# A change to a kernel

A Trainium2 kernel in raw Bass. Each change is traced through the code before it is run; then its result is given, and at the end why.

## The inputs

From the reference program:

~~~python
D_MODEL = 1024
BATCH = 1
SEQ = 1024
DEPTH = 1
HEAD_DIM = 64
N_Q_HEADS = D_MODEL // HEAD_DIM
N_KV_HEADS = N_Q_HEADS // 4
GQA_GROUP = N_Q_HEADS // N_KV_HEADS
ATTN_WIDTH = N_Q_HEADS * HEAD_DIM
KV_WIDTH = N_KV_HEADS * HEAD_DIM
WINDOW = 128
BLOCK = 128
CONV_WIDTH = D_MODEL
CONV_K = 3
D_FF = -(-8 * D_MODEL // (3 * 256)) * 256
SPLIT_SIZES = (ATTN_WIDTH, KV_WIDTH, KV_WIDTH, CONV_WIDTH, CONV_WIDTH, CONV_WIDTH, D_MODEL, D_MODEL)
IN_WIDTH = sum(SPLIT_SIZES)
SPLIT_POINTS = np.cumsum(SPLIT_SIZES)[:-1].tolist()
ALPHA = (2.0 * DEPTH) ** 0.25
BETA = (8.0 * DEPTH) ** -0.25
LN_EPS = 1e-5
NEG_INF = -1e30
kernel_name = "hybrid_shortconv_swa_sink_alibi_deepnorm"
_drawn_inputs = setup_inputs
def setup_inputs(seed: int = 0) -> dict:
    key = jax.random.key(seed)
    ks = jax.random.split(key, 13)
    f32 = jnp.float32
    x = jax.random.normal(ks[0], (BATCH, SEQ, D_MODEL), f32)
    w_in = jax.random.normal(ks[1], (DEPTH, D_MODEL, IN_WIDTH), f32) * D_MODEL ** -0.5
    conv_w = jax.random.normal(ks[2], (DEPTH, CONV_K, CONV_WIDTH), f32) * CONV_K ** -0.5
    attn_sinks = jax.random.normal(ks[3], (DEPTH, N_Q_HEADS), f32) * 0.5
    w_out = jax.random.normal(ks[4], (DEPTH, D_MODEL, D_MODEL), f32) * (D_MODEL ** -0.5 * BETA)
    ln1_g = 1.0 + 0.02 * jax.random.normal(ks[5], (DEPTH, D_MODEL), f32)
    ln1_b = 0.02 * jax.random.normal(ks[6], (DEPTH, D_MODEL), f32)
    w_gate = jax.random.normal(ks[7], (DEPTH, D_MODEL, D_FF), f32) * D_MODEL ** -0.5
    w_up = jax.random.normal(ks[8], (DEPTH, D_MODEL, D_FF), f32) * D_MODEL ** -0.5
    w_down = jax.random.normal(ks[9], (DEPTH, D_FF, D_MODEL), f32) * (D_FF ** -0.5 * BETA)
    ln2_g = 1.0 + 0.02 * jax.random.normal(ks[10], (DEPTH, D_MODEL), f32)
    ln2_b = 0.02 * jax.random.normal(ks[11], (DEPTH, D_MODEL), f32)
    return {"x": x, "w_in": w_in, "conv_w": conv_w, "attn_sinks": attn_sinks, "w_out": w_out,
            "ln1_g": ln1_g, "ln1_b": ln1_b, "w_gate": w_gate, "w_up": w_up, "w_down": w_down,
            "ln2_g": ln2_g, "ln2_b": ln2_b}
def setup_inputs(seed=0):
    import zlib
    import numpy as np
    out = dict(_drawn_inputs(seed))
    spreads = {}
    factors = {'attn_sinks': 7.906, 'ln2_g': 2.923, 'ln2_b': 2.83}
    for name, (base, spread) in spreads.items():
        noise = np.random.default_rng([zlib.crc32(name.encode()), seed]).standard_normal(out[name].shape)
        drawn = base * np.exp(spread * noise) if base else spread * noise
        out[name] = __import__('jax').numpy.asarray(drawn.astype(out[name].dtype))
    for name, factor in factors.items():
        out[name] = (out[name] * factor).astype(out[name].dtype)
    return out
~~~

## The kernel

This version passes the check below. Parts that the changes do not touch are left out, as marked.

~~~python
from contextlib import ExitStack
import numpy as np
import concourse.bass as bass
from concourse import mybir
F32 = mybir.dt.float32
F32R = mybir.dt.float32r
ALU = mybir.AluOpType
ACT = mybir.ActivationFunctionType
AX_X = mybir.AxisListType.X
P = 128
D = 1024
S = 1024
DT = D // P
HALF = 512
HD = 64
NQ, NKV = 16, 4
G = NQ // NKV
NB = S // P
DFF = 2816
FT = DFF // P
NG = FT // 2
# ... lines 22 to 24 left out
SCALE = HD ** -0.5
# ... lines 26 to 40 left out
def conv_step(c, name):
    return sum(max(conv_table(b).values()) for b in range(c)) + conv_table(c)[name]
CONV_STEPS = conv_step(NCP - 1, "taps1" if CONV_PAIRS[-1][0] == "cc" else "hid1")
HEAD_TILES = [(0, "q", 0), (0, "q", 1)]
for _k in range(NKV):
    HEAD_TILES += [(_k, "ga", 0), (_k, "ga", 1)] + ([(_k, "gc", 1), (_k, "cb", 1)] if _k in PLAIN else [])
    if _k < NKV - 1:
        HEAD_TILES += [(_k + 1, "q", 0), (_k + 1, "q", 1)]
IN_TILES = PRO_TILES + len(HEAD_TILES)
OUT_TILES = 2 * DT
UNITS = [(0, 0), (0, 1), (1, 0), (1, 1)]
for _k in range(NKV):
    _i = HEAD_TILES.index((_k, "ga", 0))
    UNITS += [(_i, 0), (_i + 1, 0), (_i, 1), (_i + 1, 1)]
    if _k in PLAIN:
        UNITS += [(_i + 2, 0), (_i + 2, 1), (_i + 3, 0), (_i + 3, 1)]
        _i += 2
    if _k < NKV - 1:
        UNITS += [(_i + 2, 0), (_i + 3, 0), (_i + 2, 1), (_i + 3, 1)]
PRE = 4
STEP = [12 if _k in PLAIN else 8 for _k in range(NKV)]
TURN_AT = [sum(8 * n for n in STEP[:_k]) for _k in range(NKV)]
def kind_count(u):
    return sum(HEAD_TILES[t][1] == HEAD_TILES[UNITS[u][0]][1] for t, _ in UNITS[:u + 1])
def last_unit(tile):
    return max(u for u, (t, _) in enumerate(UNITS) if t == tile)
def unit_end(u):
    return 8 * (u + 1 - PRE)
def block_at(b, later, later_of_short=None):
    k = b // NB
    return TURN_AT[k] + STEP[k] * (b % NB) + (later if STEP[k] == 12 else later_of_short or later)
LAST_TURN = TURN_AT[NKV - 1]
OUT_FROM = LAST_TURN + 64
def out_end(v):
    return OUT_FROM + 8 * (v + 1)
# ... lines 76 to 83 stand in the diff
    [(unit_end(last_unit(t - 2)) + 0.2, "weight", t) for t in range(2, len(HEAD_TILES))],
    [(unit_end(last_unit(len(HEAD_TILES) - 2 + v)) + 0.2, "out_weight", v) for v in range(2)],
# ... lines 86 to 93 stand in the diff
    [(LAST_TURN + 63.8, "mix_first", m) for m in (6, 7)],
    [(LAST_TURN + 99.5 + 0.1 * m, "mix_second", m) for m in range(4)],
    [(LAST_TURN + 105.4 + 0.1 * m, "mix_second", m) for m in (4, 5)],
    [(LAST_TURN + 112.4 + 0.1 * (m - 6), "mix_second", m) for m in (6, 7)])
DVE_STEPS = scheduled(
    [(unit_end(u) + (0.2 if HEAD_TILES[UNITS[u][0]][1] == "cb" else 0.9), "unit", u) for u in range(len(UNITS))
# ... lines 100 to 107 stand in the diff
    [(-27.5 + g / 4 if k == 0 else block_at(NB * k - 3 + g, 4.6, 4.1), f"bias{g}", k) for k in range(NKV)
     for g in range(2)],
    [(-27 if k == 0 else block_at(NB * k - 1, 8.5, 7.7), "sink", k) for k in range(NKV)],
    [(LAST_TURN + 14.8 + 4 * m, "mix_first", m) for m in range(6)],
    [(LAST_TURN + 64.6, "mix_first", m) for m in (6, 7)],
    [(LAST_TURN + 25.5 + 6 * m, "x_first", m) for m in range(6)],
    [(LAST_TURN + 114.5 + 0.1 * (m - 6), "x_first", m) for m in (6, 7)],
# ... lines 115 to 129 stand in the diff
PAIRS = 2 * (NG - 1)
FIRST_HIGH, SECOND_SUM, SECOND_LOW, THIRD_DIFF, FIRST_LOW, FIRST_SUM, FOURTH_DIFF = range(7)
U2, U3, UP0, GATE0, HID0, LOW0, UP1, PART1, SUM1, GATE1, HID1, LOW1 = range(1, 13)
STEPS_OF = 12
SOFT = 4
def turned(n, kb):
    return 0 if n == 0 else 2 * n - 1 + kb
NTURN = 2 * NB - 1
def build(nc, x, w_in, conv_w, sinks, w_out, ln1_g, ln1_b, w_gate, w_up, w_down, ln2_g, ln2_b, out):
    ctx = ExitStack()
    with ctx:
        def sem(name):
            return ctx.enter_context(nc.semaphore(name))
        def sb(stack, name, shape, dt=F32):
            return stack.enter_context(nc.sbuf_tensor(name, shape, dt))
# ... lines 145 to 150 left out
        ident = sb(ctx, "ident", [P, P])
        mean_of = sb(ctx, "mean_of", [P, P])
        cw = sb(ctx, "cw", [P, DT, 3])
        snk = sb(ctx, "snk", [P, NQ])
# ... lines 155 to 166 left out
        with ExitStack() as st:
# ... lines 168 to 174 left out
            vst = sb(st, "vst", [P, NKV, NB * HD])
            with ExitStack() as first:
                xs = sb(first, "xs", [P, NB, D])
# ... lines 178 to 180 left out
        with ExitStack() as st:
            tgc = sb(st, "tgc", [P, S])
            sb(st, "to_head", [P, 104])
            pt_hi = sb(st, "pt_hi", [P, 2, G * P], F32R)
            pt_lo = sb(st, "pt_lo", [P, 2, G * P], F32R)
            exps = sb(st, "exps", [P, G * 2 * P + 1])
            o_lo = sb(st, "o_lo", [HD, G * P])
            sb(st, "to_keys_too", [P, 120])
            sb(st, "under_keys", [P, 2 * S + NKV * NB * HD])
            vs_even = sb(st, "vs_even", [P, NB, 2 * HD], F32R)
            ks_hi_even = sb(st, "ks_hi_even", [P, S], F32R)
            ks_lo_even = sb(st, "ks_lo_even", [P, S], F32R)
            bias_even = sb(st, "bias_even", [P, G, 2 * P])
            q_st = sb(st, "q_st", [P, G, S], F32R)
            ks_hi = sb(st, "ks_hi", [P, S], F32R)
            ks_lo = sb(st, "ks_lo", [P, S], F32R)
            bias = sb(st, "bias", [P, G, 2 * P])
            sc = sb(st, "sc", [P, G, 2 * P + 1])
            sb(st, "to_values", [P, 120])
            vs = sb(st, "vs", [P, NB, 2 * HD], F32R)
            tga = sb(st, "tga", [P, 2, S])
            o_sum = sb(st, "o_sum", [P, 2, P])
            neg_m = sb(st, "neg_m", [P, G])
            rsum = sb(st, "rsum", [P, G])
            rden = sb(st, "rden", [P, G])
# ... lines 206 to 245 left out
        ps = ctx.enter_context(nc.psum_tensor("ps", [P, 8, HALF], F32))
        SCORE, TURN, OUT = 3, 5, 7
        def value_rows(k):
            return vs if k % 2 else vs_even
        def keys_of(k):
            return (ks_hi, ks_lo) if k % 2 else (ks_hi_even, ks_lo_even)
        def bias_of(k):
            return bias if k % 2 else bias_even
        prob = exps[:, 0:G * 2 * P].rearrange("p (g k) -> p g k", g=G)
        def prob_and_sink(g, lo):
            return exps[:, g * 2 * P + lo:(g + 1) * 2 * P + 1]
        scores_ps = ps[:, SCORE:SCORE + 2, :].rearrange("p b (g k) -> p (b g) k", k=2 * P)
        x_in = [sem(f"x_in{i}") for i in range(NB)]
        params_in = sem("params_in")
        w_in_s = [sem(f"w_landed{i}") for i in range(2)]
        tables = sem("tables")
# ... lines 262 to 266 left out
        share_s = sem("softmax_divided_on_act")
        xf_s, xf_hi_s, xf_lo_s = sem("x_form"), sem("x_form_hi"), sem("x_form_lo")
        c_in = [sem(f"conv_block_landed{i}") for i in range(4)]
        c_sum_s, c_ph, c_pl, c_prod = sem("conv_w_sum"), sem("conv_w_hi"), sem("conv_w_lo"), sem("conv_product")
        c_s1, c_tanh, c_pair = sem("conv_first_copied"), sem("conv_tanh"), sem("conv_pair_step")
        k_copied, v_copied, v_turned, v_kept = sem("k_copied"), sem("v_copied"), sem("v_turned"), sem("v_kept")
        prep_act, prep_dve = sem("head_prep_act"), sem("head_prep_dve")
# ... lines 274 to 276 left out
        scores_s, soft_s, exp_s = sem("scores_done"), sem("softmax_step"), sem("exp_done")
# ... lines 278 to 281 left out
        out_s, res_s = sem("out_unit_done"), sem("res_tile_done")
# ... lines 283 to 306 left out
        def blk(n):
            return slice(n * P, (n + 1) * P)
# ... lines 309 to 341 left out
        def block_raw(c):
            return raw[:, c // 2, 4 * (c % 2):4 * (c % 2) + 4]
        A11, A12, A21, A22 = range(4)
        def ring(w, n):
            return w[:, n % 4 // 2, 4 * (n % 2):4 * (n % 2) + 4]
        def wide(ap):
            return ap.rearrange("p t c -> p (t c)")
# ... lines 349 to 360 left out
        def x_right(i, t):
            if i in x_form:
                hi, lo = x_form[i]
# ... lines 364 to 373 left out
        def out_lo(v):
            lo = ffn_lo(out_slot(v))
# ... lines 376 to 379 left out
        MEAN, VAR, INV = 6, 7, 5
# ... lines 381 to 390 left out
        def _(sp):
# ... lines 392 to 473 left out
            last = (NG - 2) // 2
# ... lines 475 to 491 left out
        def _(pool):
# ... lines 493 to 525 left out
            def conv_weights(c):
                def landed(which):
                    pool.wait_ge(c_in[which], 16 * (c + 1))
                def low(j):
# ... lines 530 to 532 left out
                    if j in (FIRST_HIGH, SECOND_LOW, THIRD_DIFF, FIRST_LOW):
                        src = wide(src)
                    pool.tensor_tensor(wide(ring(w_lo, n)), src, fp(wide(ring(w_hi, n))),
                                       ALU.subtract).then_inc(c_pl, 1)
                landed(A21)
                landed(A22)
                pool.tensor_tensor(c_sum[:, 0], wide(block_raw(A21)), wide(block_raw(A22)), ALU.add).then_inc(c_sum_s, 1)
# ... lines 540 to 550 stand in the diff
                pool.tensor_tensor(c_sum[:, 1], wide(block_raw(A12)), c_sum[:, 1], ALU.subtract).then_inc(c_sum_s, 1)
                low(FIRST_SUM)
                low(FOURTH_DIFF)
# ... lines 554 to 562 left out
            def ffn_low_part(s):
                pool.wait_ge(fw_hi_s, s + 1)
                pool.tensor_tensor(ffn_lo(s), ffn_raw(s), fp(ffn_hi(s)), ALU.subtract).then_inc(fw_lo_s, 1)
            def channel_sum(q, m):
                if m == 0:
                    return
                pool.wait_ge(res_s, DT * q + m + 1)
                first = res[:, 0, half(q)] if m == 1 else acc[:]
# ... lines 571 to 619 left out
            def down_low_part(i, c, t, final=False):
                pool.wait_ge(wd_hi_s, i * 4 + (c + t + 1))
                lo, src, hi = wd_lo[:, t], raw_d[:], fp(wd_hi[:, t])
                if final:
                    lo, src, hi = even_odd(lo), as_pairs(src), even_odd(hi)
# ... lines 625 to 686 left out
        def _(act):
# ... lines 688 to 780 left out
            def head_unit(u):
# ... lines 782 to 785 left out
                if kind == "q":
                    if k:
                        act.wait_ge(scores_s, NB * (k - 1) + 4 * (h + 1))
                    for e in range(2):
                        rows = slice(e * HD, (e + 1) * HD)
                        act.activation(tokens(q_st[rows, 2 * j + e, half(h)]), bank[rows],
                                       ACT.Copy).then_inc(q_hi_s, 1)
                elif kind == "ga":
                    if k:
                        act.wait_ge(merge_s, 2 * (k - 1) + h + 1)
                    act.activation(tokens(tga[:, j, half(h)]), bank, ACT.Tanh, scale=0.5).then_inc(ga_s, 1)
                else:
                    if PLAIN.index(k):
                        act.wait_ge(conv_s, 4 * (PLAIN.index(k) - 1) + h + 1)
                    act.activation(tokens(tgc[:, half(h)]), bank, ACT.Tanh, scale=0.5).then_inc(gc_s, 1)
            def exponents(b):
                lo = P if b % NB == 0 else 0
                act.wait_ge(soft_s, SOFT * b + 2)
                for g in range(G):
                    if g:
                        act.wait_ge(exp_s, G * b + g)
                    act.activation(prob_and_sink(g, lo), sc[:, g, lo:], ACT.Exp, bias=neg_m[:, g:g + 1], scale=-1.0,
                                   accum_out=rsum[:, g:g + 1]).then_inc(exp_s, 1)
            def divide(b):
                lo = P if b % NB == 0 else 0
                act.wait_ge(soft_s, SOFT * b + 3)
                for g in (2, 3):
                    act.activation(prob[:, g, lo:], prob[:, g, lo:], ACT.Copy,
                                   scale=rden[:, g:g + 1]).then_inc(share_s, 1)
            def keys_high(k):
                if k == 0:
                    act.wait_ge(k_copied, 4)
                if k > 1:
                    act.wait_ge(scores_s, NB * (k - 1))
                rows = slice((k % 2) * HD, (k % 2 + 1) * HD)
                for to in range(2):
                    act.activation(keys_of(k)[0][to * HD:(to + 1) * HD], kst[rows, k // 2], ACT.Copy).then_inc(prep_act, 1)
            def value_rows_high(k):
# ... lines 824 to 827 left out
                act.activation(value_rows(k)[:, :, 0:HD], vst[:, k].rearrange("p (b d) -> p b d", b=NB),
                               ACT.Copy).then_inc(prep_act, 1)
            def probs_high(b):
                k, n = b // NB, b % NB
                for kb in range(1 if n == 0 else 0, 2):
                    act.wait_ge(turn_s, k * NTURN + (turned(n, kb) + 1))
                    act.activation(pt_hi[:, kb], ps[:, TURN + kb, :], ACT.Copy).then_inc(pt_hi_s, 1)
# ... lines 835 to 859 left out
            def norm_high(q, ms):
                for m in ms:
                    act.wait_ge(norm_s, 8 * q + m + 1)
                    act.activation(act_hi[:, m, half(q)], res[:, m, half(q)], ACT.Identity,
                                   bias=lnb[:, m:m + 1]).then_inc(n_hi_s, 1)
# ... lines 865 to 868 left out
            for step, n in ACT_STEPS:
                if step == "unit":
                    head_unit(n)
                elif step == "weight":
                    head_weight(n)
                elif step == "out_weight":
# ... lines 875 to 879 left out
                elif step == "exp":
                    exponents(n)
                elif step == "divide":
                    divide(n)
                elif step == "turn":
                    probs_high(n)
                elif step == "values":
                    values_low(n)
                elif step == "keys":
                    keys_high(n)
                elif step == "value_rows":
                    value_rows_high(n)
                elif step == "mix_first":
                    if n in (0, 6):
                        act.wait_ge(merge_s, 2 * (NKV - 1) + (n == 6))
                    if n == 0:
                        act.wait_ge(prep_dve, 8 * NKV)
                    mixer_high(0, n)
                else:
                    if n == 0:
                        act.wait_ge(scores_s, NKV * NB)
                    if n == 6:
                        act.wait_ge(merge_s, 2 * NKV)
# ... lines 903 to 907 left out
            out_high_part(12)
            squares(0, range(4, DT))
# ... lines 910 to 920 stand in the diff
                act.wait_ge(f_s, 4 * h + 2 * t + 1)
                if h:
                    act.wait_ge(hid_s, 3 * t + 1)
                act.activation(tokens(t_g[:, t]), bank_of(2 * t), ACT.Tanh, scale=0.5).then_inc(silu_s, 1)
            def silu_high(h, t):
                act.wait_ge(hid_s, 6 * h + 3 * t + 2)
                act.activation(hid_hi[:, t, half(h)], u_st[:, t], ACT.Copy, scale=0.5).then_inc(silu_s, 1)
# ... lines 928 to 932 left out
            for t in range(2):
                act.activation(wd_hi[:, t], raw_first[:, t], ACT.Copy).then_inc(wd_hi_s, 1)
            root(1)
            silu_tanh(0, 0)
            norm_high(1, range(4))
            silu_high(0, 0)
            norm_high(1, range(4, DT))
# ... lines 940 to 1031 left out
            def row_scale(i):
                act.wait_ge(inv2_s, i + 1)
                halves = i >= NB - 2
                for b in range(2 if halves else 1):
                    cols = half(b) if halves else slice(0, D)
                    act.wait_ge(rgam_s, i + 1 + b)
                    act.activation(row_out(i)[:, cols], row_out(i)[:, cols], ACT.Copy,
                                   scale=inv2[:, i % 2:i % 2 + 1]).then_inc(rscl_s, 1)
# ... lines 1040 to 1046 left out
        def _(dve):
# ... lines 1048 to 1064 left out
            def form(t):
# ... lines 1066 to 1078 left out
                for n, (i, src) in enumerate(((FIRST_SUM, one), (SECOND_SUM, two), (SECOND_LOW, four),
                                              (THIRD_DIFF, three))):
                    hi, lo = x_form[i]
# ... lines 1082 to 1094 left out
            def conv_pair(c):
# ... lines 1096 to 1140 left out
                if two:
# ... lines 1142 to 1146 left out
                    dve.tensor_tensor(y, y, cu3[:], ALU.mult).then_inc(c_pair, 1)
                else:
                    done("sum1")
                    dve.tensor_tensor(u_pad[:, 2 + HALF:2 + S], cu_st[:, 1], cu3[:], ALU.mult).then_inc(c_pair, 1)
# ... lines 1151 to 1154 left out
            def mixer_low(h, m):
                dve.wait_ge(m_hi_s, DT * h + m + 1)
                dve.scalar_tensor_tensor(out=m_lo[h][:, m], in0=res[:, m, half(h)], scalar=0.5,
                                         in1=fp(m_hi[h][:, m]), op0=ALU.mult, op1=ALU.subtract).then_inc(m_lo_s, 1)
            def keys_low(k, to):
                dve.wait_ge(prep_act, 3 * k + 3)
                rows = slice((k % 2) * HD, (k % 2 + 1) * HD)
                hi, lo = keys_of(k)
                dve.tensor_tensor(lo[to * HD:(to + 1) * HD], kst[rows, k // 2], fp(hi[rows]),
                                  ALU.subtract).then_inc(prep_dve, 1)
            def fill_bias(k, g):
                if k > 1:
                    dve.wait_ge(soft_s, SOFT * NB * (k - 1))
                slope = float(np.float32(2.0 ** (-8.0 * (G * k + g + 1) / NQ)))
                dve.scalar_tensor_tensor(out=bias_of(k)[:, g], in0=negdist[:], scalar=slope, in1=mask[:],
                                         op0=ALU.mult, op1=ALU.add).then_inc(prep_dve, 1)
            def sink_column(k):
                dve.tensor_scalar(sc[:, :, 2 * P:], snk[:, G * k:G * (k + 1)].rearrange("p (g o) -> p g o", o=1), -1.0,
                                  None, ALU.mult).then_inc(prep_dve, 1)
            def value_rows_low(k):
                dve.wait_ge(prep_act, 3 * k + 1)
                dve.tensor_tensor(value_rows(k)[:, :, HD:2 * HD], vst[:, k].rearrange("p (b d) -> p b d", b=NB),
                                  fp(value_rows(k)[:, :, 0:HD]), ALU.subtract).then_inc(prep_dve, 1)
            def head_unit(u):
# ... lines 1179 to 1181 left out
                if kind == "q":
                    for e in range(2):
                        rows, other = slice(e * HD, (e + 1) * HD), slice((1 - e) * HD, (2 - e) * HD)
                        dve.wait_ge(q_hi_s, 2 * n)
                        dve.tensor_tensor(tokens(q_st[other, 2 * j + e, cols]), bank[rows],
                                          tokens(fp(q_st[rows, 2 * j + e, cols])), ALU.subtract).then_inc(q_lo_s, 1)
                elif kind == "gc":
                    y = res[:, 2 * k + 1, cols]
                    dve.wait_ge(gc_s, n)
                    dve.scalar_tensor_tensor(out=y, in0=tgc[:, cols], scalar=1.0, in1=y, op0=ALU.add,
                                             op1=ALU.mult).then_inc(conv_s, 1)
                else:
# ... lines 1194 to 1196 left out
                    dve.tensor_tensor(y, bank, y, ALU.mult).then_inc(conv_s, 1)
            def soft_done(b, step):
                dve.wait_ge(soft_s, SOFT * b + step)
            def softmax(b):
                lo = P if b % NB == 0 else 0
                dve.wait_ge(scores_s, b + 1)
                dve.wait_ge(prep_dve, 8 * (b // NB) + 8)
                if b:
                    soft_done(b, 0)
                dve.scalar_tensor_tensor(out=sc[:, :, lo:2 * P], in0=scores_ps[:, :, lo:], scalar=-SCALE,
                                         in1=bias_of(b // NB)[:, :, lo:], op0=ALU.mult,
                                         op1=ALU.subtract).then_inc(soft_s, 1)
                soft_done(b, 1)
                dve.tensor_reduce(neg_m[:], sc[:, :, lo:], AX_X, ALU.min).then_inc(soft_s, 1)
            def normalise(b):
                lo = P if b % NB == 0 else 0
                dve.wait_ge(exp_s, G * (b + 1))
                if b:
                    dve.wait_ge(share_s, 2 * b)
                dve.reciprocal(rden[:], rsum[:]).then_inc(soft_s, 1)
                soft_done(b, 3)
                dve.tensor_tensor(prob[:, :2, lo:], prob[:, :2, lo:],
                                  rden[:, :2].rearrange("p (g o) -> p g o", o=1).broadcast_to([P, 2, 2 * P - lo]),
                                  ALU.mult).then_inc(soft_s, 1)
            def probs_low(b):
                k, n = b // NB, b % NB
                for kb in range(1 if n == 0 else 0, 2):
                    dve.wait_ge(pt_hi_s, k * NTURN + (turned(n, kb) + 1))
                    dve.tensor_tensor(pt_lo[:, kb], ps[:, TURN + kb, :], fp(pt_hi[:, kb]),
                                      ALU.subtract).then_inc(pt_lo_s, 1)
            def gate_attention(b):
# ... lines 1228 to 1231 left out
                o_ps = ps[0:HD, OUT, :].rearrange("p (e q j) -> p e j q", j=2, e=2)
                lo = o_lo[:].rearrange("p (e q j) -> p e j q", j=2, e=2)
                for e in range(2):
                    dve.tensor_tensor(o_sum[e * HD:(e + 1) * HD], o_ps[:, e], lo[:, e], ALU.add).then_inc(o_s, 1)
                dve.wait_ge(o_s, 3 * b + 2)
                dve.wait_ge(ga_s, 4 * k + 2 * (n // 4 + 1))
                dve.scalar_tensor_tensor(out=tga[:, :, blk(n)], in0=tga[:, :, blk(n)], scalar=1.0,
                                         in1=o_sum[:], op0=ALU.add, op1=ALU.mult).then_inc(o_s, 1)
            def x_sum(h, m):
                dve.wait_ge(m_lo_s, DT * h + m + 1)
                dve.tensor_tensor(res[:, m, half(h)], fp(act_hi[:, m, half(h)]), fp(act_lo[:, m, half(h)]),
                                  ALU.add).then_inc(xsum_s, 1)
            def centre(q):
                def odd_squares(m):
                    dve.wait_ge(sq_s, 8 * q + m + 1)
                    if m > 3:
                        dve.wait_ge(odd_s, 3 * q + m // 2 - 1)
                    dve.tensor_tensor(sq_acc[:, 1], sq_acc[:, 1], square_of(q, m), ALU.add).then_inc(odd_s, 1)
                dve.wait_ge(stat_s, 3 * q + 1)
                for m in range(DT):
                    tile = res[:, m, half(q)]
                    dve.tensor_tensor(tile, tile, ps[:, MEAN, :], ALU.subtract).then_inc(cen_s, 1)
                    if m == 5:
                        odd_squares(3)
                odd_squares(5)
                odd_squares(7)
            def invert(q):
                dve.wait_ge(std_s, q + 1)
                dve.reciprocal(inv[:], std[:]).then_inc(inv_s, 1)
# ... lines 1261 to 1265 left out
            def normalise_half(q, ms, at=None, between=None):
                dve.wait_ge(stat_s, 3 * q + 3)
                dve.wait_ge(sq_s, 8 * q + 8)
                for m in ms:
                    if m == at:
                        between()
                    tile = res[:, m, half(q)]
                    dve.scalar_tensor_tensor(out=tile, in0=tile, scalar=lng[:, m:m + 1], in1=ps[:, INV, :],
                                             op0=ALU.mult, op1=ALU.mult).then_inc(norm_s, 1)
                    if m > ms[0]:
                        norm_low(q, m - 1)
                norm_low(q, ms[-1])
            def out_sum(v):
                h, m = v // DT, v % DT
                dve.wait_ge(out_s, v + 1)
                dve.wait_ge(xsum_s, DT * h + m + 1)
                tile = tokens(res[:, m, half(h)])
                dve.scalar_tensor_tensor(out=tile, in0=tile, scalar=ALPHA,
                                         in1=bank_of(out_bank(v)), op0=ALU.mult, op1=ALU.add).then_inc(res_s, 1)
            for step, n in DVE_STEPS:
# ... lines 1286 to 1291 left out
                elif step == "turn":
                    probs_low(n)
                elif step == "values":
                    gate_attention(n)
                elif step in ("keys0", "keys1"):
                    keys_low(n, int(step[4]))
                elif step in ("bias0", "bias1"):
                    for g in range(2):
                        fill_bias(n, 2 * int(step[4]) + g)
                elif step == "sink":
                    sink_column(n)
                elif step == "value_rows":
                    value_rows_low(n)
                elif step == "mix_first":
                    mixer_low(0, n)
                elif step == "mix_second":
                    mixer_low(1, n)
                elif step == "x_first":
                    x_sum(0, n)
                elif step == "x_second":
# ... lines 1312 to 1329 stand in the diff
                    dve.wait_ge(hid_s, 3 * t + 3)
                dve.scalar_tensor_tensor(out=tokens(u_st[:, t]), in0=tokens(t_g[:, t]), scalar=1.0, in1=bank_of(2 * t),
                                         op0=ALU.add, op1=ALU.mult).then_inc(hid_s, 1)
                dve.wait_ge(f_s, 4 * h + 2 * t + 2)
                dve.wait_ge(hid_s, 6 * h + 3 * t + 1)
                dve.tensor_tensor(tokens(u_st[:, t]), tokens(u_st[:, t]), bank_of(2 * t + 1), ALU.mult).then_inc(hid_s, 1)
            def hidden_low(h, t):
                dve.wait_ge(silu_s, 4 * h + 2 * t + 2)
                dve.scalar_tensor_tensor(out=hid_lo[:, t, half(h)], in0=u_st[:, t], scalar=0.5,
                                         in1=fp(hid_hi[:, t, half(h)]), op0=ALU.mult,
                                         op1=ALU.subtract).then_inc(hid_s, 1)
# ... lines 1341 to 1343 left out
            def token_sums(t):
                if t:
                    dve.wait_ge(alo_s, 2 * t)
                dve.tensor_tensor(u3[:], res[:, t, half(1)], res[:, t, half(0)], ALU.subtract).then_inc(asum_s, 1)
                dve.wait_ge(asum_s, 3 * t + 1)
                dve.scalar_tensor_tensor(out=w_sum[:, 0], in0=res[:, 4 + t, half(1)], scalar=lnb[:, 4 + t:5 + t],
                                         in1=u3[:], op0=ALU.add, op1=ALU.subtract).then_inc(asum_s, 1)
# ... lines 1351 to 1464 left out
            last = (NG - 2) // 2
# ... lines 1466 to 1515 left out
        def _(pe):
            def low_last(bank, w_h, w_l, a_hi, a_lo, tiles, ready, low):
# ... lines 1518 to 1522 left out
                for t in range(tiles):
                    last = pe.matmul(bank, w_l(t), folded(a_hi(t)), start=False, stop=(t == tiles - 1))
                return last
            def product(bank, w_h, w_l, a_hi, a_lo, tiles, ready=None):
                for t in range(tiles):
                    if ready is not None:
                        ready(t)
                    hi, lo = folded(a_hi(t)), folded(a_lo(t))
                    pe.matmul(bank, w_h(t), hi, start=(t == 0), stop=False)
                    pe.matmul(bank, w_h(t), lo, start=False, stop=False)
                    last = pe.matmul(bank, w_l(t), hi, start=False, stop=(t == tiles - 1))
# ... lines 1534 to 1541 left out
            def turn_x(i):
# ... lines 1543 to 1546 left out
                for c in range(4):
                    last = pe.transpose(ps[:, 4 + i % 4, blk(c)], xs[:, st, blk(4 * cg + c)], ident[:])
                last.then_inc(x_turned, 1)
            def turn_v(i):
# ... lines 1551 to 1553 left out
                for b in range(4):
                    last = pe.transpose(ps[:, 3 + i % 2, blk(b)], u_pad[:, 2 + (i % 2) * HALF + b * P:2 + (i % 2) * HALF + (b + 1) * P],
# ... lines 1556 to 1597 left out
            def conv_product(c, j):
# ... lines 1599 to 1623 left out
                out, on = ps[:, bank, :], j in (THIRD_DIFF, FIRST_LOW)
                for t in range(4):
                    hi, lo = ring(w_hi, n)[:, t], ring(w_lo, n)[:, t]
# ... lines 1627 to 1629 left out
                    last = pe.matmul(out, lo, b_hi, start=False, stop=(t == 3), skip_group_check=True)
                last.then_inc(c_prod, 1)
            for c in range(NCP):
                for j in range(7):
                    conv_product(c, j)
            def scores(b):
                k, n = b // NB, b % NB
                if n == 0:
                    pe.wait_ge(prep_dve, 8 * k + 3)
                    pe.wait_ge(q_lo_s, 8 * k + (4 if k else 6))
                if n == 4:
                    pe.wait_ge(q_lo_s, 8 * k + 8)
                if b:
                    pe.wait_ge(soft_s, SOFT * (b - 1) + 1)
                keys = slice(max(n - 1, 0) * P, (n + 1) * P)
                k_hi, k_lo = keys_of(k)
                for g in range(G):
                    dst = scores_ps[:, g, (P if n == 0 else 0):]
                    pe.matmul(dst, q_st[:, g, blk(n)], k_hi[:, keys], start=True, stop=False)
                    last = pe.matmul(dst, q_st[:, g, blk(n)], k_lo[:, keys], start=False, stop=True)
                last.then_inc(scores_s, 1)
            def turn_probs(b):
                k, n = b // NB, b % NB
                pe.wait_ge(soft_s, SOFT * b + SOFT)
                pe.wait_ge(share_s, 2 * b + 2)
                if b:
                    pe.wait_ge(pt_lo_s, k * NTURN + turned(n, 1 if n == 0 else 0))
                for kb in range(1 if n == 0 else 0, 2):
                    for g in range(G):
                        last = pe.transpose(ps[:, TURN + kb, blk(g)], prob[:, g, blk(kb)], ident[:])
                    last.then_inc(turn_s, 1)
            def values(b):
                k, n = b // NB, b % NB
                pe.wait_ge(pt_lo_s, k * NTURN + (turned(n, 1) + 1))
                if n == 0:
                    pe.wait_ge(prep_dve, 8 * k + 1)
                if b:
                    pe.wait_ge(o_s, 3 * (b - 1) + 2)
                kbs = [1] if n == 0 else [0, 1]
                for kb in kbs:
                    for part in (pt_hi, pt_lo):
                        last = pe.matmul(ps[:, OUT, :], value_rows(k)[:, n - 1 + kb, :], folded(part[:, kb]),
                                         start=(kb == kbs[0] and part is pt_hi),
                                         stop=(kb == 1 and part is pt_lo))
# ... lines 1674 to 1681 stand in the diff
                elif u == 1:
                    pe.wait_ge(c_pair, conv_step(NCP - 1, "sum1"))
                elif u >= 3:
                    pe.wait_ge(*consumed(u - 3))
                slot, hook = tile % 2, weave(attention_in(unit_end(u - 1)))
                count = PRO_TILES + tile + 1
                if h == 0:
                    pe.wait_ge(w_hi_s, count)
                    low_last(ps[:, head_bank(u), :], lambda t: w_hi[:, slot, t], lambda t: w_lo[:, slot, t],
                             lambda t: act_hi[:, t, half(0)], lambda t: act_lo[:, t, half(0)], DT, hook,
                             lambda: pe.wait_ge(w_lo_s, count)).then_inc(unit_s, 1)
                else:
                    project(slot, h, head_bank(u), hook).then_inc(unit_s, 1)
            def mean(q):
                pe.wait_ge(acc_s, 7 * (q + 1))
                pe.matmul(ps[:, MEAN, :], mean_of[:], acc[:], start=True, stop=True).then_inc(stat_s, 1)
            def variance(q):
                pe.wait_ge(even_s, 3 * (q + 1))
                pe.wait_ge(odd_s, 3 * (q + 1))
                for b in range(4):
                    for part in range(2):
                        last = pe.matmul(ps[:, VAR, b:b + 1], sq_acc[:, part, blk(b)], mean_of[:, 0:1],
                                         start=(part == 0), stop=(part == 1))
                last.then_inc(stat_s, 1)
            def spread(q):
                pe.wait_ge(inv_s, q + 1)
                for b in range(4):
                    last = pe.matmul(ps[:, INV, blk(b)], inv[:, b:b + 1].broadcast_to([P, P]), ident[:],
                                     start=True, stop=True)
                last.then_inc(stat_s, 1)
            def project_out(h, v, at={}):
                if v >= OB:
                    pe.wait_ge(res_s, v - OB + 1)
                elif v < 3:
                    pe.wait_ge(*consumed(len(UNITS) - 3 + v))
                else:
                    pe.wait_ge(soft_s, SOFT * (NKV * NB - 1) + 1)
                bank = ps[:, out_bank(v), :]
                hook = weave(at, lambda t: pe.wait_ge(m_lo_s, DT * h + t + 1))
                if 0 < v < DT:
                    pe.wait_ge(w_hi_s, v + (IN_TILES + 1))
                    return low_last(bank, lambda t: out_hi(v)[:, t], lambda t: out_lo(v)[:, t],
                                    lambda t: m_hi[h][:, t], lambda t: m_lo[h][:, t], DT, hook,
                                    lambda: pe.wait_ge(w_lo_s, v + (IN_TILES + 1))).then_inc(out_s, 1)
                pe.wait_ge(w_lo_s, v + (IN_TILES + 1))
                return product(bank, lambda t: out_hi(v)[:, t], lambda t: out_lo(v)[:, t],
                               lambda t: m_hi[h][:, t], lambda t: m_lo[h][:, t], DT, hook).then_inc(out_s, 1)
# ... lines 1729 to 1736 stand in the diff
                w_h, w_l = ffn_hi(s), ffn_lo(s)
                product(ps[:, s, :], lambda t: w_h[:, t], lambda t: w_l[:, t],
                        lambda t: act_hi[:, t, half(h)], lambda t: act_lo[:, t, half(h)], DT,
                        ready).then_inc(f_s, 1)
            def down(i, c, h, m):
# ... lines 1742 to 1750 left out
                product(ps[:, 4 + v % 4, :], lambda t: wd_hi[:, t, blk(m)], lambda t: wd_lo[:, t, blk(m)],
                        lambda t: hid_hi[:, t, half(h)], lambda t: hid_lo[:, t, half(h)], 2).then_inc(d_s, 1)
            head_hooks = {0: {5: lambda: mean(1)}, 2: {3: lambda: variance(1), 5: lambda: spread(1)}}
            for s in range(4):
                pe.wait_ge(res_s, OUT_TILES - 3 + s)
                gate_up(0, s, weave(head_hooks.get(s, {}),
# ... lines 1757 to 1763 left out
            def pair_product(i, c, j):
# ... lines 1765 to 1781 left out
                for t in range(4):
                    hi, lo = ring(w_hi, n)[:, t], ring(w_lo, n)[:, t]
# ... lines 1784 to 1786 left out
                    last = pe.matmul(out, lo, b_hi, start=False, stop=(t == 3), skip_group_check=True)
# ... lines 1788 to 1806 left out
            def last_rows(i):
# ... lines 1808 to 1815 left out
                for b in range(2):
# ... lines 1817 to 1820 left out
                    for t in range(2):
# ... lines 1822 to 1824 left out
                        last = pe.matmul(bank, hid_lo[:, t, blk(i)], w_h, start=False, stop=(t == 1))
# ... lines 1826 to 1842 left out
~~~

## The check

Each version is built for the chip and then run in the instruction-level simulator with its race detector on. The run must end, and the outputs must be finite and agree with the reference within bounds. A version can fail by a data race, a semaphore race, a deadlock, NaN or inf, wrong values, a read of memory that it has not written, or a refusal by the build. The simulator fills memory that was never written with NaN and refuses most reads of bytes that still belong to an earlier tile.

## Change 1, to the kernel above

~~~diff
--- before.py
+++ after.py
@@ -76,8 +76,8 @@
 def scheduled(*groups):
     return [(step, n) for _, step, n in sorted((at, step, n) for group in groups for at, step, n in group)]
 BLOCKS = range(NKV * NB)
-PE_STEPS = sorted([(block_at(b, 0), "scores", b) for b in BLOCKS] + [(block_at(b, 14, 11), "turn", b) for b in BLOCKS]
-                  + [(block_at(b, 20, 18), "values", b) for b in BLOCKS])
+PE_STEPS = sorted([(block_at(b, 0), "scores", b) for b in BLOCKS] + [(block_at(b, 14, 12.5), "turn", b) for b in BLOCKS]
+                  + [(block_at(b, 20, 20.4), "values", b) for b in BLOCKS])
 ACT_STEPS = scheduled(
     [(unit_end(u) + 0.1, "unit", u) for u in range(len(UNITS)) if HEAD_TILES[UNITS[u][0]][1] != "cb"],
     [(-40, "weight", 0), (-33, "weight", 1)],
@@ -86,8 +86,8 @@
     [(out_end(v - 2) + 0.2, "out_weight", v) for v in range(2, DT)],
     [(block_at(b, 4.3), "exp", b) for b in BLOCKS],
     [(block_at(b, 8.4, 7.7), "divide", b) for b in BLOCKS],
-    [(block_at(b, 15.2, 12.1), "turn", b) for b in BLOCKS],
-    [(block_at(b, 21.2, 19.1), "values", b) for b in BLOCKS],
+    [(block_at(b, 15.2, 13.6), "turn", b) for b in BLOCKS],
+    [(block_at(b, 21.2, 21.5), "values", b) for b in BLOCKS],
     [(-30 if k == 0 else block_at(NB * k - 6, 8.1), "keys", k) for k in range(NKV)],
     [(-31 if k == 0 else block_at(NB * k - 7, 8.1), "value_rows", k) for k in range(NKV)],
     [(LAST_TURN + 14 + 4 * m, "mix_first", m) for m in range(6)],
@@ -100,8 +100,8 @@
      if HEAD_TILES[UNITS[u][0]][1] != "ga"],
     [(block_at(b, 1), "scores", b) for b in BLOCKS],
     [(block_at(b, 8.2, 7.5), "exp", b) for b in BLOCKS],
-    [(block_at(b, 16.2, 13), "turn", b) for b in BLOCKS],
-    [(block_at(b, 22.2, 20.2), "values", b) for b in BLOCKS],
+    [(block_at(b, 16.2, 16.3), "turn", b) for b in BLOCKS],
+    [(block_at(b, 22.2, 25.5), "values", b) for b in BLOCKS],
     [(-29 if k == 0 else block_at(NB * k - 6, 4.6, 4.1), "value_rows", k) for k in range(NKV)],
     [(-28.5 + to / 4 if k == 0 else block_at(NB * k - 5 + to, 4.6, 4.1), f"keys{to}", k) for k in range(NKV)
      for to in range(2)],
@@ -115,15 +115,15 @@
     [(out_end(v) + 0.3, "out_sum", v) for v in range(DT)],
     [(LAST_TURN + 101 + 0.1 * m, "mix_second", m) for m in range(2)],
     [(LAST_TURN + 107 + 0.1 * m, "mix_second", m) for m in range(2, 6)],
-    [(LAST_TURN + 113.2 + 0.1 * (m - 6), "mix_second", m) for m in (6, 7)],
+    [(LAST_TURN + 112 + 0.1 * (m - 6), "mix_second", m) for m in (6, 7)],
     [(out_end(DT - 2) + 0.4, "x_second", 0)],
-    [(out_end(DT - 1) + 0.4 + 0.1 * m, "x_second", m) for m in range(1, DT)])
+    [(out_end(DT - 1) + 0.4 + 0.1 * m, "x_second", m) for m in range(1, 3)])
 POOL_STEPS = scheduled(
     [(-39, "weight", 0), (-32, "weight", 1)],
     [(unit_end(last_unit(t - 2)) + 1.5, "weight", t) for t in range(2, len(HEAD_TILES))],
     [(unit_end(last_unit(len(HEAD_TILES) - 2 + v)) + 1.5, "out_weight", v) for v in range(2)],
-    [(block_at(NB * k + 3, 25, 23), "merge_first", k) for k in range(NKV)],
-    [(block_at(NB * k + 7, 25.5, 23.5), "merge_second", k) for k in range(NKV)],
+    [(block_at(NB * k + 3, 25, 28), "merge_first", k) for k in range(NKV)],
+    [(block_at(NB * k + 7, 25.5, 28.5), "merge_second", k) for k in range(NKV)],
     [(out_end(v - 2) + 1.5, "out_weight", v) for v in range(2, DT)],
     [(out_end(m) + 2, "channel_sum", m) for m in range(6)])
 WARM = [14, 6, 8, 2, 0]
@@ -540,11 +540,16 @@
                 landed(A11)
                 pool.wait_ge(c_sum_s, 4 * c + 1)
                 pool.tensor_tensor(c_sum[:, 1], c_sum[:, 0], wide(block_raw(A11)), ALU.subtract).then_inc(c_sum_s, 1)
+                def third():
+                    pool.tensor_tensor(wide(block_raw(A21)), wide(block_raw(A11)), wide(block_raw(A21)),
+                                       ALU.subtract).then_inc(c_sum_s, 1)
                 low(FIRST_HIGH)
                 low(SECOND_SUM)
+                if c == 0:
+                    third()
                 low(SECOND_LOW)
-                pool.tensor_tensor(wide(block_raw(A21)), wide(block_raw(A11)), wide(block_raw(A21)),
-                                   ALU.subtract).then_inc(c_sum_s, 1)
+                if c:
+                    third()
                 low(THIRD_DIFF)
                 low(FIRST_LOW)
                 pool.wait_ge(c_pl, 7 * c + 2)
@@ -910,11 +915,12 @@
             out_high_part(13)
             root(0)
             ffn_high_part(0, out_s, DT)
+            norm_high(0, range(3))
             out_high_part(14)
             out_high_part(15)
-            norm_high(0, range(4))
+            norm_high(0, range(3, 6))
             ffn_high_part(1, out_s, DT)
-            norm_high(0, range(4, DT))
+            norm_high(0, range(6, DT))
             ffn_high_part(2, out_s, 13)
             ffn_high_part(3, out_s, 14)
             def silu_tanh(h, t):
@@ -1312,18 +1318,26 @@
                     x_sum(1, n)
                 else:
                     out_sum(n)
-            for v in range(DT, OUT_TILES):
-                if v != OUT_TILES - 2:
-                    out_sum(v)
-                if v == DT + 1:
-                    dve.wait_ge(res_s, DT)
-                    centre(0)
-                if v == DT + 3:
-                    invert(0)
-                if v == DT + 4:
-                    normalise_half(0, range(4))
-                if v == DT + 5:
-                    normalise_half(0, range(4, DT), 6, lambda: out_sum(OUT_TILES - 2))
+            out_sum(DT)
+            dve.wait_ge(res_s, DT)
+            centre(0)
+            x_sum(1, 3)
+            out_sum(DT + 1)
+            x_sum(1, 4)
+            x_sum(1, 5)
+            out_sum(DT + 2)
+            invert(0)
+            x_sum(1, 6)
+            out_sum(DT + 3)
+            normalise_half(0, range(2))
+            x_sum(1, 7)
+            normalise_half(0, range(2, 3))
+            out_sum(DT + 4)
+            normalise_half(0, range(3, 6))
+            out_sum(DT + 5)
+            normalise_half(0, range(6, DT))
+            out_sum(DT + 6)
+            out_sum(DT + 7)
             def hidden_up(h, t):
                 dve.wait_ge(silu_s, 4 * h + 2 * t + 1)
                 if h:
@@ -1674,8 +1688,11 @@
                 last.then_inc(values_s, 1)
             attend = {"scores": scores, "turn": turn_probs, "values": values}
             def attention_in(first):
-                return {at - first: (lambda step=step, b=b: attend[step](b)) for at, step, b in PE_STEPS
-                        if first <= at < first + 8}
+                def slot(t):
+                    for at, step, b in PE_STEPS:
+                        if first + t <= at < first + t + 1:
+                            attend[step](b)
+                return {t: (lambda t=t: slot(t)) for t in range(8)}
             for u, (tile, h) in enumerate(UNITS):
                 if u == 0:
                     pe.wait_ge(c_pair, conv_step(NCP - 1, "gate0"))
@@ -1729,8 +1746,7 @@
             for v in range(DT):
                 project_out(0, v, attention_in(OUT_FROM + 8 * v))
             for v in range(DT, 2 * DT):
-                project_out(1, v, {DT + 1: {2: lambda: mean(0)}, DT + 3: {7: lambda: variance(0)},
-                                   DT + 4: {4: lambda: spread(0)}}.get(v, {}))
+                project_out(1, v, {DT: {7: lambda: mean(0)}, DT + 3: {0: lambda: variance(0), 5: lambda: spread(0)}}.get(v, {}))
             def gate_up(h, s, ready=None):
                 if h == 0:
                     pe.wait_ge(fw_lo_s, s + 1)
~~~

### Trace

1. Hunks in order.
 - `PE_STEPS`: on short heads (STEP 8), turn moves 11 → 12.5 and values 18 → 20.4.
 - `ACT_STEPS`: short turn moves 12.1 → 13.6 and values 19.1 → 21.5. `exp` stays at 4.3.
 - `DVE_STEPS`: short turn moves 13 → 16.3 and values 20.2 → 25.5. `mix_second` 6, 7 move to 112, and `x_second` is cut to m 0..2.
 - `POOL_STEPS`: the short merges move to 28 and 28.5.
 - Pool conv weights: `third()` moves before `low(SECOND_LOW)` for c == 0 (raw A21, `c_sum_s`).
 - Scalar: `norm_high(0, …)` is split 3/3/2 (`act_hi`).
 - Vector: the second-half loop is unrolled, with x_sum, centre, invert and normalise interleaved (`res`, `norm_s`, `res_s`).
 - PE: `attention_in` groups steps by whole slot, and mean/variance/spread get new hooks.

2. `attention_in`. Keys t = 0..7 cover `first + t <= at < first + t + 1`, so 12.5 and 20.4 land in slots 12 and 20. Consecutive units start 8 apart, so each step falls in exactly one slot, and within a slot the sorted order holds. On a short head, values(b-1) is at 8b+12.4 and turn(b) at 8b+12.5, both in slot 4, with values first. No step is lost.

3. Which heads are short? `OUT_FROM = LAST_TURN + 64` needs eight units after LAST_TURN. The last head adds four "ga" units, plus four more only if it is in PLAIN, so head 3 has STEP 12. The PLAIN line itself is left out, but `later_of_short` values are given throughout, so short heads are taken to exist among heads 0 to 2.

4. `pt_hi`/`pt_lo` and the TURN bank on a short head. turn(b) waits `pt_lo_s` for block b-1, given by DVE at 8b+8.3. ACT probs_high(b) waits `turn_s`. Could it overwrite `pt_hi` while values(b-1) still reads it? PE issues values(b-1) before the transposes of b, and the Trainium skill's TensorE page says matmuls complete in program order, so `turn_s` implies those reads are finished. This closes.

5. The OUT bank. values(b) waits `o_s` 3(b-1)+2, raised by DVE values(b-1) at 8b+17.5; PE is at 8b+20.4. ACT values(b-1) is at 8b+13.5, after PE's 8b+12.4. No cycle appears in these positions.

6. `exps`. Writer: `exponents(b)`, with `act.wait_ge(soft_s, SOFT * b + 2)`, writes `prob_and_sink(g, lo)`. Reader: `turn_probs(b)`, with `pe.transpose(ps[:, TURN + kb, blk(g)], prob[:, g, blk(kb)], ident[:])`. There is one `exps` buffer for all blocks. What keeps exponents(b+1) from overwriting block b's probabilities before PE has transposed them?
 Old short positions on ACT: turn(b) at 8b+12.1 and exp(b+1) at 8b+8+4.3 = 8b+12.3. probs_high(b) came first and waits `turn_s` for both kb, so every transpose of b was complete before exponents(b+1) ran.
 New short positions: exp(b+1) at 8b+12.3, turn(b) at 8b+13.6. The order is reversed, and `turn_s` of block b has not been waited on when exponents(b+1) starts.
 Long heads: turn(b) 12b+15.2, exp(b+1) 12b+16.3. Still ordered.

7. Does another chain order it? exponents(b+1) waits `soft_s` 4(b+1)+2, the reduction in softmax(b+1). For b = 2 of a short head that starts at block 0, this is soft_s >= 14.
 - DVE softmax(3) waits `scores_s` 4 and soft_s 12, the latter from normalise(2).
 - PE scores(3) is at 24, while turn(2) is at 16+12.5 = 28.5. The scores are issued earlier, so scores_s says nothing of the transposes.
 - normalise(2) precedes turn(2): PE waits for it, not the reverse.
 - DVE before softmax(3) (at 25) has run probs_low(1) at 24.3, which knows only turn(1). probs_low(2) is at 32.3.
 - ACT between divide(2) at 23.7 and exp(3) at 28.3 has a head unit and the `keys` step of head 1 at 24.1, a weight near 24.2 and possibly probs_high(1) at 21.6 before them. These depend on PE work that precedes 28.5. ACT probs_high(2) is at 29.6.
 No printed wait connects turn(2)'s completion with exponents(3).

8. Bytes: for n = 2 and 3, lo = 0, so exponents(3) writes columns g·256 .. g·256+256 for each g, the very columns that transposes of block 2 read through `prob[:, g, blk(kb)]`. For n = 0, then b = 1, turn(0) reads `blk(1)`, columns 128..255 of each group, also written by exponents(1). At the last pair inside head 0, b = 6 and 7, the positions are 60.5 on PE against ACT exp at 60.3: the same gap. The reader is on PE and the writer on ACT; the two queues have only semaphores between them.

9. Deadlock in this part? exponents(b+1) needs scores(b+1) (8b+8), normalise(b) and softmax(b+1), none of which waits on ACT probs_high(b). turn(b) needs `share_s` 2b+2 and soft_s 4b+4, both given before. No cycle, so the run reaches the unordered pair.

10. Remaining places. `c_sum_s` receives its increments in the same sequence, since `third()` moves only past a `low`. SECOND_LOW's source line is left out, so whether it reads A21 is not shown. In the tail, centre(0) follows out_sum(8), whose `out_s` 9 comes after mean(0) in PE's hook 7; mean needs Pool's sums, which need `res_s` 8 from out_sum(0..7), already issued. invert(0) precedes out_sum(11), while variance and spread are in v = 11's hooks; invert needs only variance, in hook 0, and spread in hook 5 follows. norm_high(0, range(3)) needs three normalised tiles, issued before out_sum(12), and delays only parts 14 and 15. `mix_second` 6, 7 at 112 follow DVE values of the last block at 106.2, so merge can finish. No fault is seen there.

11. Weighing: the reversed ACT order at 12.3 and 13.6 leaves the write of `exps` by exponents(b+1) unordered with PE's reads in turn_probs(b), on every short head. No semaphore orders this on any schedule, so the race detector should report it. Wrong probabilities are the possible consequence but rank after it. The forecast is a data race.

Verdict before the run: it fails with a data race (chance of passing: 5 in 100).

### Result

The version failed with a data race.

~~~text
RaceCondition: Single-core race (core 0)
WRITE(exps) without proper synchronization with prior op READ(exps) which is PE instruction #1707, but this WRITE is only synchronized with PE instructions through #1698.
Prior Instruction I-7523 :  PE Matmult wait:S[softmax_divided_on_act]>=2 out=[dt.float32@ps_set+3072:[[4096, 128], [1, 128]]] in=[dt.float32@ident_set:[[128, 128], [1, 128]], dt.float32@exps_set+128:[[1025, 128], [1, 128]]] start_tensor_calc=True stop_tensor_calc=True is_transpose=True tile_size=(128, 128) tile_position=(0, 0) 
Current Instruction I-1870 : ACT Activation wait:S[softmax_step]>=6 out=[dt.float32@exps_set:[[1025, 128], [1, 257]], dt.float32@rsum_set:[[4, 128], [1, 1]]] in=[dt.float32@sc_set:[[1028, 128], [1, 257]], dt.float32@neg_m_set:[[4, 128], [1, 1]], -1, 0] func=ActivationFunctionType.Exp  update:S[exp_done]++1
~~~

## Trying a fix

Step 6 found this fault. The message is its first case, b = 1: `softmax_step` >= 6 is SOFT * 1 + 2, `softmax_divided_on_act` >= 2 belongs to `turn_probs(0)`, and `exps_set+128` is `blk(1)`. `exponents(b)` needs a `turn_s` wait for block b-1.

~~~diff
--- before.py
+++ after.py
@@ -807,4 +807,6 @@
                 lo = P if b % NB == 0 else 0
                 act.wait_ge(soft_s, SOFT * b + 2)
+                if b:
+                    act.wait_ge(turn_s, (b - 1) // NB * NTURN + turned((b - 1) % NB, 1) + 1)
                 for g in range(G):
                     if g:
~~~

The count is 1 after block 0, 2n + 1 after block n, and 15 per head, so it covers every transpose of block b-1, head boundaries included. `turn_probs(b-1)` needs `divide(b-1)` and `pt_lo_s` for block b-2, all given by ACT work before `exponents(b)`, so no cycle appears. The main risk is a second fault that the race hid: the new `spread(0)` hook in unit 11 against `root(0)`, which follows `out_high_part(13)`, whose waits are left out. Chance of passing: 80 in 100.

The patched version deadlocked.

~~~text
DeadlockException: Deadlock detected!
simulate(): machine quiescent with 11 timeline(s) still parked — deadlock:
  Core 0: ACT waits for PL, PL waits for DVE, DVE waits for ACT.
  The program has branches, so an instruction said to be still to come may never run.
  Core 0: ACT is stuck at I-2449 (EventSemaphore, just before kernel.py:848): merge_done (Sem156) is 5 and must be >= 6. PL I-887 (TensorTensor, kernel.py:567) would add 1, but PL is stuck at it; 2 more instructions would add to it.
  Core 0: PL is stuck at I-887 (TensorTensor, kernel.py:567): o_step (Sem155) is 69 and must be >= 72. DVE I-4484 (TensorTensor, kernel.py:1243) would add 1, but comes 3 instructions after I-4479, where DVE is stuck; 26 more instructions would add to it.
[cut]
~~~

### A second try, on top of the first

The race on `exps` is gone; a deadlock that it hid now shows, and the message is cut. `merge_done` >= 6 is `2 * (NKV - 1)`, the wait of `mix_first` 0 on ACT at LAST_TURN+14. Pool's sixth merge, `merge_second` of head 2, needs `o_step` >= 72, that is 3 * 24, so `gate_attention(23)`. The change moved that from LAST_TURN-8+20.2 = +12.2 to -8+25.5 = +17.5 on DVE. Before it, at +14.8, DVE runs `mixer_low(0, 0)`, which waits for `m_hi_s`, likely raised by the `mixer_high` that ACT has not begun. DVE must take m = 0 after +17.5. ACT must take it after its turn at +15.2 too, since `probs_low(24)` at +16.2 needs `pt_hi_s`. Shifting m = 0 keeps the change's new positions and the wait.

~~~diff
--- before.py
+++ after.py
@@ -91,5 +91,5 @@
     [(-30 if k == 0 else block_at(NB * k - 6, 8.1), "keys", k) for k in range(NKV)],
     [(-31 if k == 0 else block_at(NB * k - 7, 8.1), "value_rows", k) for k in range(NKV)],
-    [(LAST_TURN + 14 + 4 * m, "mix_first", m) for m in range(6)],
+    [(LAST_TURN + (14 + 4 * m if m else 17.3), "mix_first", m) for m in range(6)],
     [(LAST_TURN + 63.8, "mix_first", m) for m in (6, 7)],
     [(LAST_TURN + 99.5 + 0.1 * m, "mix_second", m) for m in range(4)],
@@ -109,5 +109,5 @@
      for g in range(2)],
     [(-27 if k == 0 else block_at(NB * k - 1, 8.5, 7.7), "sink", k) for k in range(NKV)],
-    [(LAST_TURN + 14.8 + 4 * m, "mix_first", m) for m in range(6)],
+    [(LAST_TURN + (14.8 + 4 * m if m else 17.8), "mix_first", m) for m in range(6)],
     [(LAST_TURN + 64.6, "mix_first", m) for m in (6, 7)],
     [(LAST_TURN + 25.5 + 6 * m, "x_first", m) for m in range(6)],
~~~

ACT now does its turn at +15.2, unit at +16.1 and exponents at +16.3 before `mix_first` 0 at +17.3, so DVE reaches `gate_attention(23)` at +17.5 and Pool can merge. DVE takes m = 0 at +17.8 and m = 1 still at +18.8, so the order of the tiles stays. No count changes. The remaining risk lies in the tail, where the unrolled DVE sequence and the earlier variance and spread hooks meet waits in left-out lines. Chance of passing: 77 in 100.

The patched version passed the check.

The run confirms both patches together on the simulator; the patched version was not run on a chip. They cure the race and the deadlock. Given up are the overlap of block b's transposes with `exponents(b+1)` on short heads, and `mix_first` 0's earlier place. The first forecast has "all given by ACT work"; DVE raises `pt_lo_s`. The second cause guessed, as it said, at the left-out `mixer_high` raising `m_hi_s`. The line with DVE's own wait is cut from the message, so that DVE stood at `mixer_low(0, 0)` is inferred from the positions; the patch that passed agrees with it. The `spread(0)` worry did not come true.

## Why change 1 failed

Two rules decide the case. In a buffer that all blocks share, the next write must be ordered after every read of the old contents by another engine, by a wait of its own or by one earlier on its queue. Before the change ACT `turn` at 12.1 preceded `exp` of the next block at 12.3, so the `turn_s` wait in `probs_high` protected `exps`. The skill's overview page says that engines synchronise only through semaphores, so a chip could transpose overwritten probabilities (not run).

The second rule concerns the deadlock: on in-order queues, no wait may stand ahead of a step that its own producer needs. Before the change the last block of head 2 had its DVE `values` at LAST_TURN + 12.2 and its merge on Pool at LAST_TURN - 8 + 23.5 = + 15.5. DVE had therefore passed `values` before `mixer_low(0, 0)`, and the wait of ACT at + 14 could be met. The moved positions left both `mix_first` 0 entries where they were.

The trace in hindsight. The forecast was right and by the real cause of the first message. Steps 6 to 8 decided it: 12.3 against 13.6 on ACT, and no chain from PE's transposes. What the trace missed is the deadlock that the race hid. Step 9 looked for a cycle only in the softmax chain, and step 10 checked the merge behind `mix_second` 6 and 7 but not the one behind `mix_first` 0.

Step 3 took short heads as given because the PLAIN line is left out. The first message shows that head 0 is short, and the deadlock shows it of head 2, since a long head 2 would have its last DVE `values` at LAST_TURN - 12 + 22.2 = + 10.2. Step 10 left the source of SECOND_LOW open; the patched version keeps the early `third()` and the reordered tail and passes, which settles those doubts for the simulator.

To carry over. When a schedule moves a step later on one queue, check each shared buffer whose overwrite was protected only by that step's wait coming earlier on the same queue, here ACT's `turn_s` wait before the next block's `exp`. Then check every step that waits for the moved one, across head boundaries too: here `mix_first` 0 waits for the merge of the head before.
